# A change to a kernel

A Trainium2 kernel in Tile. Each change is traced through the code before it is run; then its result is given, and at the end why.

## The inputs

From the reference program:

~~~python
D_MODEL = 1024
BATCH = 1
SEQ = 128
DEPTH = 2
DEC_BATCH = 1
DEC_SEQ = 1024
PAST_LEN = 256
GRID_W = 64
N_MIXERS = 2
N_HYENA = (DEPTH + 1) // 2
N_MLA = DEPTH // 2
EPS = 1e-6
HY_WIDTH = D_MODEL
SHORT_CONV = 3
FILTER_BANDS = 16
FILTER_EMB = 1 + 2 * FILTER_BANDS
FILTER_HIDDEN = 64
FAST_DECAY_PCT = 0.3
SLOW_DECAY_PCT = 1.5
DECAY_TARGET = 1e-2
N_HEADS = 16
Q_LORA = 384
KV_LORA = 256
QK_NOPE = 64
QK_ROPE = 32
V_HEAD = 64
ROPE_THETA = 10000.0
Q_BLOCK = 128
MLA_IN = Q_LORA + KV_LORA + QK_ROPE + N_HEADS * V_HEAD
kernel_name = 'hybrid_hyena_mla_diffusion_step'
_drawn_inputs = setup_inputs
def setup_inputs(seed: int = 0) -> dict:
    key = jax.random.key(seed)
    ks = iter(jax.random.split(key, 40))
    f32 = jnp.float32
    def nrm(shape, s=1.0):
        return jax.random.normal(next(ks), shape, f32) * s
    D = D_MODEL
    return {
        'x_prompt': nrm((BATCH, SEQ, D)),
        'x_sample': nrm((DEC_BATCH, DEC_SEQ, D)),
        'cache_ckv': nrm((DEC_BATCH, N_MLA, PAST_LEN, KV_LORA)),
        'cache_kpe': nrm((DEC_BATCH, N_MLA, PAST_LEN, QK_ROPE)),
        'c': nrm((DEC_BATCH, D)),
        'c_ctx': nrm((D,)),
        'norm_w': 1.0 + nrm((DEPTH, D), 0.02),
        'ada_w': nrm((DEPTH, D, 3 * D), 0.5 * D ** -0.5),
        'ada_b': nrm((DEPTH, 3 * D), 0.02),
        'hy_w_in': nrm((N_HYENA, D, 4 * HY_WIDTH), D ** -0.5),
        'hy_conv_w': nrm((N_HYENA, SHORT_CONV, 3 * HY_WIDTH), 0.5),
        'hy_conv_b': nrm((N_HYENA, 3 * HY_WIDTH), 0.02),
        'hy_f_w1': nrm((N_HYENA, FILTER_EMB, FILTER_HIDDEN), FILTER_EMB ** -0.5),
        'hy_f_b1': nrm((N_HYENA, FILTER_HIDDEN), 0.02),
        'hy_f_freq': 1.0 + nrm((N_HYENA, FILTER_HIDDEN), 0.1),
        'hy_f_w2': nrm((N_HYENA, FILTER_HIDDEN, FILTER_HIDDEN), FILTER_HIDDEN ** -0.5),
        'hy_f_b2': nrm((N_HYENA, FILTER_HIDDEN), 0.02),
        'hy_f_w3': nrm((N_HYENA, FILTER_HIDDEN, 2 * HY_WIDTH), FILTER_HIDDEN ** -0.5),
        'hy_f_bias': nrm((N_HYENA, HY_WIDTH), 0.1),
        'hy_w_out': nrm((N_HYENA, HY_WIDTH, D), HY_WIDTH ** -0.5),
        'mla_w_in': nrm((N_MLA, D, MLA_IN), D ** -0.5),
        'mla_q_norm': 1.0 + nrm((N_MLA, Q_LORA), 0.02),
        'mla_w_qb': nrm((N_MLA, Q_LORA, N_HEADS * (QK_NOPE + QK_ROPE)), Q_LORA ** -0.5),
        'mla_kv_norm': 1.0 + nrm((N_MLA, KV_LORA), 0.02),
        'mla_w_kvb': nrm((N_MLA, KV_LORA, N_HEADS * (QK_NOPE + V_HEAD)), KV_LORA ** -0.5),
        'mla_w_o': nrm((N_MLA, N_HEADS * V_HEAD, D), (N_HEADS * V_HEAD) ** -0.5),
        'final_norm': 1.0 + nrm((D,), 0.02),
    }
def setup_inputs(seed=0):
    import zlib
    import numpy as np
    out = dict(_drawn_inputs(seed))
    spreads = {}
    factors = {'cache_ckv': 8.0,
     'cache_kpe': 8.0,
     'norm_w': 2.977,
     'hy_conv_b': 8.0,
     'hy_f_b1': 8.0,
     'hy_f_freq': 8.0,
     'hy_f_b2': 8.0,
     'hy_f_bias': 3.347,
     'mla_q_norm': 8.0,
     'mla_kv_norm': 7.321,
     'final_norm': 7.588}
    for name, (base, spread) in spreads.items():
        noise = np.random.default_rng([zlib.crc32(name.encode()), seed]).standard_normal(out[name].shape)
        drawn = base * np.exp(spread * noise) if base else spread * noise
        out[name] = __import__('jax').numpy.asarray(drawn.astype(out[name].dtype))
    for name, factor in factors.items():
        out[name] = (out[name] * factor).astype(out[name].dtype)
    return out
~~~

## The kernel

This version passes the check below. Parts that the changes do not touch are left out, as marked.

~~~python
import math
import numpy as np
import concourse.bacc as bacc
import concourse.bass as bass
import concourse.tile as tile
from concourse import mybir
from concourse.bass_utils import run_bass_kernel_spmd
F32 = mybir.dt.float32
F32R = mybir.dt.float32r
AF = mybir.ActivationFunctionType
ALU = mybir.AluOpType
AX = mybir.AxisListType
PSUM = bass.MemoryType.PSUM
DRAM = bass.MemoryType.DRAM
P = 128
D = 1024
# ... lines 17 to 26 left out
LAST = ()
# ... lines 28 to 31 left out
EV = lambda k, c: False
AK = 4, 2
K4B = 3
GB = 2
HP = ()
W_LO = "dve"
FK, FB, FN = 4, 1, 256
ORDER = """tm0 qm sm1 th0 tm1 sm0 tl0 fm qe sx1 th1 sm2 fx tm2 ql th2 a0 sx0 tm4 sx2 se2 sm3 se0 tl1 sm4 tl2 sx3 th4 se1 sm5 tm3 a1 th3 sx4 sx5 se5 tl4 se3
qm qe qm qm tl3 qe qe a2 r a4 ql a3 ql ql se4 ec et"""
AO = [int(s[1]) for s in ORDER.split() if s[0] == "a"]
# ... lines 42 to 48 stand in the diff
NT = 9
T = NT * P
EPS = 1e-6
NH = 16
QL, KVL, NOPE, ROPE, VH = 384, 256, 64, 32, 64
SCALE = 1.0 / math.sqrt(NOPE + ROPE)
RT = math.sqrt(0.5)
C1 = math.cos(math.pi / 8)
TN = math.tan(math.pi / 8)
TWO_PI = 2.0 * math.pi
# ... lines 59 to 63 left out
NK = 1408
C_COND, C_NORM, C_ADAB, C_CW, C_CB, C_QN, C_DC, C_FB = 0, 16, 32, 64, 136, 160, 163, 171
N_COLS = C_FB + 8
class K:
    def __init__(self, nc, tc, a):
        self.nc, self.tc, self.a = nc, tc, a
        self.V, self.S, self.G, self.PE = nc.vector, nc.scalar, nc.gpsimd, nc.tensor
    def pool(self, name, bufs=1, space=None, side=None):
        kw = {} if space is None else {"space": space}
        return self.tc.tile_pool(name=name, bufs=bufs, side=side, reuse_waits="tile", **kw)
    def hi(self, eng, out, src):
        if eng == "act":
            self.S.activation(out, src, AF.Copy)
        elif eng == "pool":
            self.G.tensor_scalar(out, src, 1.0, 0.0, ALU.mult, ALU.add)
        else:
            self.V.tensor_copy(out, src)
    def lo(self, eng, out, src, hi):
        e = self.V if eng == "dve" else self.G
        e.tensor_tensor(out, src, hi.bitcast(F32), ALU.subtract)
    def tt(self, out, x, y, op, eng=None):
        (eng or self.V).tensor_tensor(out, x, y, op)
    def stt(self, out, x, s, y, op1, op0=ALU.mult):
        self.V.scalar_tensor_tensor(out, x, s, y, op0, op1)
    def ada_chunk(self, layer, o, n, pool, ps, kk, bufs):
        pt = ps.tile([P, 512], F32, name="ada_ps", tag=self.ada_tag, bufs=self.nada)[:, 0:n]
# ... lines 90 to 101 left out
    def ada_turn(self, layer, m, o, n, ev, ps):
        pt = ps.tile([P, 512], F32, name="ada_ps", tag=self.ada_tag, bufs=self.nada)[:, 0:n]
# ... lines 104 to 107 left out
        bias = self.cols[:, c + b:c + e].unsqueeze(2).broadcast_to([P, e - b, 2])
# ... lines 109 to 115 left out
        pt = ps.tile([P, 512], F32, name="ada_ps", tag=self.ada_tag, bufs=self.nada)[:, 0:n]
        self.PE.matmul(pt[0:2, :], self.sel, ev, start=True, stop=True)
        row = pool.tile([2, n], F32, name="ada_row", tag="ada_row", bufs=1)
# ... lines 119 to 129 left out
        self.S.activation(junk, src, AF.Square, accum_out=ss)
        sd = pool.tile([P, 1], F32, name="sd_" + tag, tag="sd_" + tag)
        self.S.activation(sd, ss, AF.Sqrt, bias=self.eps, scale=1.0 / n)
# ... lines 133 to 135 left out
    def norm(self, xs, ys, pool, eng=None):
# ... lines 137 to 147 left out
        pt = ps.tile([P, 512], F32, name=tag, tag=tag, bufs=bufs)
# ... lines 149 to 194 left out
    def filters(self, pool, ps, hs):
# ... lines 196 to 214 left out
        top, low = slice(0, 64), slice(64, P)
# ... lines 216 to 221 left out
        pool, ps, hs = q["fpool"], q["ps"], q["hs"]
# ... lines 223 to 262 left out
        pt = ps.tile([P, 512], F32, name="sf_ps", tag="sf_ps", bufs=self.nsf)
# ... lines 264 to 267 left out
        tt, stt, A_, S_ = self.tt, self.stt, ALU.add, ALU.subtract
# ... lines 269 to 304 left out
    def dft_tile(self, k0, ab, q):
        pool, fh, fl = q["pool"], q["fch"], q["fcl"]
        hi = pool.tile([P, 3, 256], F32R, name="ab_hi")
        lo = pool.tile([P, 3, 256], F32R, name="ab_lo")
        self.hi("act", hi[:, 0:2], ab)
        self.lo("dve", lo[:, 0:2], ab, hi[:, 0:2])
        pt = q["ps"].tile([P, 2, 256], F32, name="df_ps", tag="df_ps", bufs=2)
# ... lines 312 to 392 left out
    def hyena_group(self, g, q):
        nc, pool, ps = self.nc, q["pool"], q["ps"]
# ... lines 395 to 398 left out
        q.update(E=E, O=O, SP=SP, T=Tt, g=g)
# ... lines 400 to 411 left out
        pt = ps.tile([P, 512], F32, name="sf_ps", tag="sf_ps", bufs=self.nsf)
        self.PE.transpose(pt[:, 0:P], v[:, 1025:1153], self.ident)
        self.S.copy(SP[:, 0:P], pt[:, 0:P])
        def emit(k0, ab):
            pt = self.dft_tile(k0, ab, q)
            pr = pool.tile([P, 2, P], F32, name="pr_o")
# ... lines 418 to 423 left out
        pt = ps.tile([P, 2, 256], F32, name="df_ps", tag="df_ps", bufs=2)
# ... lines 425 to 430 left out
        pp = pool.tile([P, 2, P], F32, name="pr_p", bufs=1)
        self.product(pt, True, q, pp)
        nc.sync.dma_start(q["PP"][g], pp)
    def gate_group(self, g, q, y=None):
        nc = self.nc
        x0 = self.conv_in(g, q)
        gt = q["early"].tile([P, 1153], F32, name="cv", bufs=3)
# ... lines 438 to 453 left out
    def load_const(self, pool, name, n, stage, tag="cst", step=256, queue=None, bufs=2):
# ... lines 455 to 459 left out
        hi = pool.tile([P, n], F32R, name=name + "_h", bufs=1)
        lo = pool.tile([P, n], F32R, name=name + "_l", bufs=1)
# ... lines 462 to 468 left out
    def inverse(self, g, q):
        nc, pool, ps = self.nc, q["pool"], q["ps"]
# ... lines 471 to 485 left out
        tt, stt = self.tt, self.stt
# ... lines 487 to 493 left out
        def two(t, i, j):
# ... lines 495 to 517 left out
        pt = ps.tile([P, 2, 256], F32, name="iv_ps", tag="iv_ps", bufs=3)
# ... lines 519 to 527 left out
        self.tt(y, y, xg, ALU.mult, self.G if g in YG else None)
    def load_w(self, src, pool, ncol, tag, bufs, raw_bufs=2, hi_eng="act", lo_eng="dve", lo_bufs=None, step=2, tag_raw="w_raw", size=None, stage=None):
        kt = src.shape[1]
        size = size or ncol
        h = pool.tile([P, kt, size], F32R, name=tag + "_h", tag=tag + "_h", bufs=bufs)[:, :, 0:ncol]
        l = pool.tile([P, kt, size], F32R, name=tag + "_l", tag=tag + "_l", bufs=lo_bufs or bufs)[:, :, 0:ncol]
        for k in range(0, kt, step):
            n = min(step, kt - k)
            raw = (stage or pool).tile([P, step, size], F32, name=tag_raw, tag=tag_raw, bufs=raw_bufs)[:, :, 0:ncol]
            self.nc.sync.dma_start(raw[:, :n], src[:, k:k + n, :])
            self.hi(hi_eng, h[:, k:k + n], raw[:, :n])
            self.lo(lo_eng, l[:, k:k + n], raw[:, :n], h[:, k:k + n])
        return h, l
# ... lines 541 to 544 left out
    def run(self):
        nc, tc, a = self.nc, self.tc, self.a
        with tc.tile_pool(name="small", bufs=1) as small, tc.tile_pool(name="dram", bufs=1, space=DRAM) as dr:
# ... lines 548 to 567 left out
    def hyena(self):
        nc, a, dr = self.nc, self.a, self.dr
# ... lines 570 to 574 left out
        hy = tc.alloc_tile_pool(name="hy", bufs=1, side="left", reuse_waits="tile")
        early = tc.alloc_tile_pool(name="early", bufs=1, side="left", reuse_waits="tile")
        ips = tc.alloc_tile_pool(name="ips", bufs=1, space=PSUM, reuse_waits="tile")
        self.hT, self.lT = hT, lT = [], []
        for c in range(3):
            hT.append(hy.tile([P, 8, 384], F32R, name=f"hT{c}"))
            lT.append(hy.tile([P, 8, 384], F32R, name=f"lT{c}"))
# ... lines 582 to 589 left out
        with self.pool("hsp", side="right") as hp:
            hs = hp.tile([P, T], F32R, name="hs")
            q.update(hs=hs)
            with self.pool("fp", 2, side="right") as fp, self.pool("ap", side="right") as ap, \
# ... lines 594 to 613 left out
                pts = [[ips.tile([P, 384], F32, name="ip_ps", tag="ip_ps", bufs=3) for _ in range(3)],
                       [ps.tile([P, 512], F32, name="sf_ps", tag="sf_ps", bufs=3)[:, 0:384] for _ in range(3)]]
                A = self.small.tile([P, 8, 2], F32, name="ada_A0")
                B = m0[:, 0:8, :]
# ... lines 618 to 669 left out
        with self.pool("pc", side="right") as pc, self.pool("pb1", 1, side="right") as pool, \
# ... lines 671 to 678 left out
            last = q["dft"][LAST] if LAST else q["last"]
# ... lines 680 to 712 left out
        lh = tc.alloc_tile_pool(name="lh", bufs=1, side="left", reuse_waits="tile")
        lhh, lhl = [], []
        for g in range(8):
            lhh.append(lh.tile([P, T], F32R, name=f"lhh{g}"))
            lhl.append(lh.tile([P, T], F32R, name=f"lhl{g}"))
# ... lines 718 to 721 left out
        A = self.small.tile([P, 8, 2], F32, name="ada_A1")
        self.ada_mod(1, m1, A, slice(0, 8))
        return lh, lhh, lhl, wp, wo, gd, (A, m1[:, 0:8, :])
    def w_out(self, px, wp, ps, lhh, lhl, wo, gd, A, B):
        nc, a = self.nc, self.a
        wo.append(self.load_w(a["w_out"][1], px, 512, "wo1", 1, raw_bufs=WRB, step=1))
        gb = self.load_gate(px, gd, "gb0")
        for tiles in WT:
            xs = [self.load_x(px, t, XB) for t in tiles]
            for h in range(2):
                o = slice(512 * h, 512 * h + 512)
                for x, t in zip(xs, tiles):
                    pt = ps.tile([P, 512], F32, name="wo_ps", tag="wo_ps", bufs=4)
                    self.mm3(pt, lhh, lhl, slice(P * t, P * t + P), *wo[h], 8)
                    tm = px.tile([P, 512], F32, name="wo_t", tag="wo_t", bufs=1)
                    self.tt(tm, pt, gb[:, 1 if t == 8 else 0, o], ALU.mult)
                    self.tt(x[:, o], x[:, o], tm, ALU.add, self.G)
            for x, t in zip(xs, tiles):
                nc.sync.dma_start(self.x1d[t], x)
            for i in range(0, len(tiles), 2):
                self.norm_mod(xs[i:i + 2], tiles[i:i + 2], px, ps, A, B, lhh, lhl)
    def split_t(self, ps, srcs, o, hT, lT, k, scale=None):
        n = len(srcs) * P
        pt = ps.tile([P, 512], F32, name="nm_ps", tag="nm_ps", bufs=3)
        for i, s in enumerate(srcs):
            self.PE.transpose(pt[:, P * i:P * i + P], s, self.ident)
        h, l = hT[:, k, o:o + n], lT[:, k, o:o + n]
        if scale is None:
            self.hi("act", h, pt[:, :n])
            self.lo("dve", l, pt[:, :n], h)
        else:
            self.S.activation(h, pt[:, :n], AF.Copy, scale=scale)
            self.V.scalar_tensor_tensor(l, pt[:, :n], scale, h.bitcast(F32), ALU.mult, ALU.subtract)
    def mla(self, lh, hT, lT, wp, wo, gd, AB):
        tc, dr = self.tc, self.dr
        GD = [dr.tile([P, T], F32, name=f"gate{k}") for k in range(8)]
        OG = [dr.tile([P, T], F32, name=f"og{k}") for k in range(8)]
        with self.pool("mcs", space=PSUM) as ps:
            with self.pool("wox", side="right") as px:
                self.w_out(px, wp, ps, hT, lT, wo, gd[0], *AB)
                self.mla_gate(0, px, ps, hT, lT, GD, 1)
# ... lines 763 to 789 stand in the diff
                    self.lo("dve", l, pt[:, :P * n], h)
                for h in range(1, 4):
                    self.mla_gate(h, wpool, ps, hT, lT, GD, 2)
                    if h == 1:
                        self.load_kq(m, "wk", 0, "act", "dve")
                        self.load_kq(m, "wq", 0, "act", "dve")
            lh.release()
            with self.pool("at") as at:
                self.attend(at, m)
                k4p.release()
                with self.pool("aw") as pool:
                    m["pool"] = pool
                    for last in self.attention(m):
                        if last:
                            wkq.release()
                            md.release()
                            e = self.out_load()
                    self.out_t(OG, e["pool"], ((0, 512),), *e["o"], "pool", "pool")
            self.mla_out(ps, OG, e, gd[1])
            e["pool"].release()
    def mla_in(self, pool, wpool, ps, hT, lT, m):
        nc, a = self.nc, self.a
        qnh, qnl, ckh, ckl, kp = m["qnh"], m["qnl"], m["ckh"], m["ckl"], m["kp"]
        qkv = pool.tile([P, NT, 672], F32, name="qkv", bufs=1)
        for h in range(2):
            wh, wl = self.load_w(a["wm_a"][h], wpool, 336, "wm", 2, raw_bufs=2, step=1, tag_raw="wm_raw")
            for t in range(NT):
                pt = ps.tile([P, 512], F32, name="wo_ps", tag="wo_ps", bufs=4)
                self.mm3(pt[:, :336], hT, lT, slice(P * t, P * t + P), wh, wl, 8)
                self.S.copy(qkv[:, t, 336 * h:336 * h + 336], pt[:, :336])
        kvr = pool.tile([P, KVL], F32, name="kvr", bufs=1)
        nc.sync.dma_start(kvr, a["kv_norm"].partition_broadcast(P))
        rt = pool.tile([P, 2, 8, ROPE], F32, name="rope_k", bufs=1)
        nc.sync.dma_start(rt, a["rope_k"])
        rq, ck = [], []
        for t in range(NT):
            r = self.rstd(pool, qkv[:, t, 0:QL], QL, "q")
            self.V.tensor_scalar(qkv[:, t, 0:QL], qkv[:, t, 0:QL], r, None, ALU.mult)
# ... lines 828 to 831 left out
        nc.sync.dma_start(a["s_kpe"], qkv[:, 8, QL + KVL:672])
        for g in range(3):
# ... lines 834 to 837 left out
            for k in range(2):
                self.split_t(ps, [qkv[:, t, QL + P * k:QL + P * k + P] for t in tiles],
                             512 * g if g < 2 else 1280, ckh, ckl, k)
        cc = pool.tile([P, 2, KVL], F32, name="c_ckv", bufs=1)
        nc.sync.dma_start(cc, a["c_ckv"].rearrange("(t p) c -> p t c", p=P))
        for k in range(2):
            self.split_t(ps, [cc[:, t, P * k:P * k + P] for t in range(2)], 1024, ckh, ckl, k)
        nc.sync.dma_start(kp[:, 8:10, :], a["c_kpe"].rearrange("(t p) c -> p t c", p=P))
        self.V.tensor_copy(kp[:, 10, :], qkv[:, 8, QL + KVL:672])
        x = qkv[:, 0:8, QL + KVL:672]
        t1 = pool.tile([P, 8, ROPE], F32, name="rk1", bufs=1)
        t2 = pool.tile([P, 8, ROPE], F32, name="rk2", bufs=1)
        self.tt(t1, x, rt[:, 0], ALU.mult)
        for o in (0, 16):
            for s in range(2):
                d, f = o + 8 * s, o + 8 * (1 - s)
                self.tt(t2[:, :, d:d + 8], x[:, :, f:f + 8], rt[:, 1, :, d:d + 8], ALU.mult)
        self.tt(kp[:, 0:8, :], t1, t2, ALU.add)
    def mla_gate(self, h, pool, ps, hT, lT, GD, bufs):
        wh, wl = self.load_w(self.a["wm_g"][h], pool, 256, "wm", bufs, raw_bufs=2, step=1, tag_raw="wm_raw",
                             size=336 if h else 256)
        for o in range(0, T, 384):
            for i in range(2):
                w = slice(P * i, P * i + P)
                pt = ps.tile([P, 512], F32, name="wo_ps", tag="wo_ps", bufs=4)[:, :384]
                for k in range(8):
                    for s, (a, b) in enumerate(((wh, hT), (wl, hT), (wh, lT))):
                        self.PE.matmul(pt, a[:, k, w], b[k][:, o:o + 384], start=s == 0 and k == 0, stop=s == 2 and k == 7)
                g = pool.tile([P, 384], F32, name="gsil", bufs=GB)
                self.S.activation(g, pt, AF.Silu)
                (self.nc.sync if h else self.nc.scalar).dma_start(GD[2 * h + i][:, o:o + 384], g)
    def attend(self, at, m):
# ... lines 870 to 887 stand in the diff
    def proj(self, m, w, kt, o, xh, xl, xo, n):
        pt = m["ps"].tile([P, 512], F32, name=PJ[0], tag=PJ[0], bufs=PJ[1])
        c = slice(xo, xo + n)
        wh, wl = w
        for s, (x, y) in enumerate(((wh, xh), (wl, xh), (wh, xl))):
# ... lines 893 to 917 stand in the diff
        pt = m["ps"].tile([P, 512], F32, name=VJ[0], tag=VJ[0], bufs=VJ[1])
        for s, (x, w) in enumerate(((ckh, wh), (ckh, wl), (ckl, wh))):
            for k in range(2):
                self.PE.matmul(pt[:, :256], x[:, k, P * t:P * t + P], w[:, k, 256:512], start=s == 0 and k == 0, stop=s == 2 and k == 1)
        yield
        pv = pt[:, :256].rearrange("p (j d) -> p j d", d=VH)
        self.hi("act", V[:, t, :, 0:VH], pv)
# ... lines 925 to 949 stand in the diff
        order = (0, 2, 1, 3)
        def start(n):
# ... lines 952 to 967 stand in the diff
                    pass
        m["fin"] = None
# ... lines 970 to 980 stand in the diff
            for G in range(4):
                for ci in range(4):
                    yield G == 3 and ci == 3
                    todo = [[], [], [], []]
                    nxt = None
                    if ci < 3 or G < 3:
                        nxt, work = start(4 * G + ci + 1)
                        for x, w in zip(QX[ci], work):
                            todo[x].append(w)
                    if ci == 3 and G < 3:
                        for x in (1, 3):
                            todo[x] += [self.k_proj(m, x // 2, b) for b in range(3)]
                    if ci == 2:
                        pp = self.prompt(m, nxt)
                    for x in PX[ci]:
# ... lines 996 to 1001 stand in the diff
                            self.load_kq(m, ("wk", "wq")[x // 3], G + 1, "pool", "pool")
                        u = nx
                    cur = nxt
                if G < 3:
                    now(self.v_proj(m, t) for t in range(11))
        self.finish(m, "fm")
        self.finish(m, "fx")
    def steps(self, m, u, nx):
        begun = [[], []]
        def begin():
            w = u["todo"].pop(0)
# ... lines 1013 to 1015 left out
            begun[0].append(w)
        def go_on(part):
            if begun[part]:
                w = begun[part].pop(0)
                next(w, None)
                if part == 0:
                    begun[1].append(w)
        for s in ORDER.split():
# ... lines 1024 to 1028 left out
            elif not u:
                pass
            elif what[0] != "q":
                self.step(m, u, what, n)
            elif what != "qm":
                go_on(int(what == "ql"))
            elif u["todo"]:
                begin()
        if nx:
            sm = nx["sm"]
            for b in (1, 2):
                self.tt(sm[:, :, 0], sm[:, :, 0], sm[:, :, b], ALU.add, self.G)
        while u and (u["todo"] or any(begun)):
# ... lines 1042 to 1044 left out
    def step(self, m, u, what, n):
        pool, ps, gt, j = m["pool"], m["ps"], u["gt"], u["j"]
        if what == "tm":
            pt = ps.tile([P, 512], F32, name="nm_ps", tag="nm_ps", bufs=3)
            for i in range(4):
                self.PE.transpose(pt[:, P * i:P * i + P], u["p"][i % 2][n // 2][:, P * (2 * (n % 2) + i // 2):P * (2 * (n % 2) + i // 2) + P], self.ident)
            u[n] = [pt] + [pool.tile([P, 512], F32R, name="pt_" + x, bufs=PTN) for x in "hl"]
        elif what == "th":
            self.hi("act", u[n][1], u[n][0])
        elif what == "tl":
            self.lo("dve", u[n][2], u[n][0], u[n][1])
        elif what == "a":
            first, final = AO[0], AO[-1]
            if n == first:
                u["po"] = ps.tile([P, 512], F32, name="av_ps", tag="av_ps", bufs=1)
            for s in range(2):
                for e in range(2):
                    self.PE.matmul(u["po"][:, :256], m["V"][:, 2 * n + e, j, :], u[n][1 + s][:, 256 * e:256 * e + 256],
                                   start=n == first and e + s == 0, stop=n == final and e + s == 2)
        elif what == "r":
            if not u["odd"]:
                m["rr"] = pool.tile([P, 2, P], F32, name="rr", bufs=2)
            r = u["sm"][:, :, 3:4]
            self.V.reciprocal(r, u["sm"][:, :, 0:1])
            self.G.tensor_copy(m["rr"][:, :, VH * u["odd"]:VH * u["odd"] + VH], r.broadcast_to([P, 2, VH]))
        elif what == "ec":
            if not u["odd"]:
                m["ot"], m["ov"] = (pool.tile([P, 256], F32, name=n, bufs=1) for n in ("ot", "ov"))
            self.half(m["ov"], u["po"][:, :256], u["odd"])
# ... lines 1074 to 1080 stand in the diff
        x, y = slice(64, 128), slice(0, 64)
        if not odd:
            x, y = y, x
        self.S.copy(ov[x], po[y])
    def halves(self, out, po, ov, odd):
        x = slice(64, 128) if odd else slice(0, 64)
        self.tt(out[x], po[x], ov[x], ALU.add)
    def finish(self, m, what):
        if not m["fin"]:
            return
        pt, ot, g, rr, out = m["fin"]
        if what == "fm":
            for i in range(2):
                self.PE.transpose(pt[:, P * i:P * i + P], rr[:, i], self.ident)
        else:
            ov = m["ov"]
            self.S.copy(ov, pt)
            self.tt(g, ov, g, ALU.mult, self.G)
            self.tt(g, ot, g, ALU.mult, self.G)
            self.nc.gpsimd.dma_start(out, g)
            m["fin"] = None
# ... lines 1102 to 1118 stand in the diff
                              accum_out=sm[:, j:j + 1])
        yield
        yield
        pt = ps.tile([P, 512], F32, name="nm_ps", tag="nm_ps", bufs=3)
        for j in range(4):
            self.PE.transpose(pt[:, P * j:P * j + P], p[:, P * j:P * j + P], self.ident)
        yield
        h, l = (pool.tile([P, 512], F32R, name="pt_" + x, bufs=PTN) for x in "hl")
# ... lines 1127 to 1133 stand in the diff
        yield
        po = ps.tile([P, 512], F32, name="nm_ps", tag="nm_ps", bufs=3)
        for j in range(4):
            for s, x in enumerate((h, l)):
# ... lines 1138 to 1144 stand in the diff
        yield
        for odd in range(2):
            self.halves(ot, heads(po)[:, 2 * odd:2 * odd + 2], ov, odd)
        yield
        for i in range(2):
            self.PE.transpose(po[:, P * i:P * i + P], rr[:, i], self.ident)
        yield
        yield
        self.tt(g, po[:, :256].rearrange("p (i c) -> p i c", c=P), g, ALU.mult)
        self.tt(g, ot, g, ALU.mult, self.G)
        for i in range(2):
            self.nc.sync.dma_start(m["OG"][2 * c["G"] + i][:, T - P:T], g[:, i])
    def score(self, m, c, what, i, b):
# ... lines 1158 to 1190 stand in the diff
                d += w
            self.hi(hi, oh[:, k, :n], x)
            self.lo(lo, ol[:, k, :n], x, oh[:, k, :n])
    def mla_out(self, ps, OG, e, gd):
        nc, a = self.nc, self.a
        with self.pool("ew", 2, side="left") as pool:
            with self.urgent():
                gb = self.load_gate(pool, gd, "gb1")
                ws = e["w"] + [self.load_w(a["w_o"][1], pool, 512, "wo1", 1, raw_bufs=2, step=1)]
            fin = pool.tile([P, D], F32, name="fin", bufs=1)
            nc.sync.dma_start(fin, a["fin_norm"].partition_broadcast(P))
            for tiles, parts in ((range(4), None), ((8, 4, 5), ((1024, P), (512, 256))), ((6, 7), ((768, 256),))):
                if parts:
                    oh, ol = (pool.tile([P, 8, 384], F32R, name=n) for n in ("oh", "ol"))
                    self.out_t(OG, pool, parts, oh, ol, "act", "dve")
# ... lines 1206 to 1209 left out
                for t in tiles:
                    x = pool.tile([P, D], F32, name="x_in", bufs=6)
                    nc.sync.dma_start(x, self.x1d[t])
                    xs.append((x, pool.tile([P, 2], F32, name="e_ss", bufs=6)))
                for h in range(2):
                    o = slice(512 * h, 512 * h + 512)
                    for i, t in enumerate(tiles):
                        x, ss = xs[i]
                        pt = ps.tile([P, 512], F32, name="wo_ps", tag="wo_ps", bufs=4)
                        self.mm3(pt, *o8, slice(P * i, P * i + P), *ws[h], 8)
                        tm = pool.tile([P, 512], F32, name="wo_t")
                        self.tt(tm, pt, gb[:, 1 if t == 8 else 0, o], ALU.mult)
                        self.tt(x[:, o], x[:, o], tm, ALU.add)
                        self.S.activation(tm, x[:, o], AF.Square, accum_out=ss[:, h:h + 1])
                for (x, ss), t in zip(xs, tiles):
                    self.tt(ss[:, 0:1], ss[:, 0:1], ss[:, 1:2], ALU.add)
                    self.S.activation(ss[:, 0:1], ss[:, 0:1], AF.Sqrt, bias=self.eps, scale=1.0 / D)
# ... lines 1227 to 1232 left out
def _constants():
# ... lines 1234 to 1240 left out
    low = m < 64
# ... lines 1242 to 1256 left out
    low = p < 64
# ... lines 1258 to 1260 left out
    i = np.where(low, -2 * np.sin(t0), -2 * np.sin(t8))
    i[0] = np.cos(np.pi * m[0])
    sg = np.where(low, 1, -1)
    r, i = np.concatenate([r, sg * r], 1), np.concatenate([i, sg * i], 1)
    ic = [r / n, i / n]
    for k0 in range(1, 8):
        t = ang(k0, m, p)
        ic.append(np.concatenate([-np.sin(t), np.cos(t), np.sin(t)], 1) * (2 / n))
    out["ic"] = np.concatenate(ic, 1).astype(f32)
# ... lines 1270 to 1273 left out
    out["ip"] = (np.concatenate([r, i], 1) / 256).astype(f32)
    z = []
    for L in (1024, 128):
# ... lines 1277 to 1279 left out
        z.append(np.concatenate([t, np.cos(bands * w), -np.sin(bands * w)], 1).T)
    out["zemb"] = np.ascontiguousarray(np.concatenate(z, 1)).astype(f32)
# ... lines 1282 to 1285 left out
    out["trow"] = np.concatenate([ts, tp])
    out["ident"] = np.eye(P, dtype=f32)
    sel = np.zeros((P, 2), f32)
    for g in range(4):
        for c in range(2):
            sel[32 * g + c, c] = 1
    out["sel"] = sel
    inv = f32(10000.0) ** (-np.arange(0, 16, 2, dtype=f32) / f32(16))
    tok = np.arange(1024)
    ar = (tok // 64).astype(f32)[:, None] * inv
    ac = (tok % 64).astype(f32)[:, None] * inv
    cs = np.concatenate([np.cos(ar), np.cos(ar), np.cos(ac), np.cos(ac)], 1).astype(f32)
# ... lines 1298 to 1308 stand in the diff
def _ktiles(w, cols):
    k, n = w.shape
    return np.ascontiguousarray(w.reshape(k // P, P, n // cols, cols).transpose(2, 1, 0, 3))
def _layout(i):
    k = _constants()
    out = {n: v for n, v in k.items() if n[0] != "_"}
    cond = np.stack([_columns(i["c"][0]), _columns(i["c_ctx"])], 2).reshape(P, 16)
    cw = i["hy_conv_w"][0].reshape(3, 24, P).transpose(2, 1, 0).reshape(P, 72)
    out["cols"] = np.ascontiguousarray(np.concatenate(
        [cond, _columns(i["norm_w"][0]), _columns(i["norm_w"][1]),
         _columns(i["ada_b"][0][:2048]), _columns(i["ada_b"][1][:2048]), cw, _columns(i["hy_conv_b"][0]),
         _columns(i["mla_q_norm"][0]), _columns(k["_decay"]), _columns(i["hy_f_bias"][0])], 1))
    out["xs"], out["xp"] = i["x_sample"][0], i["x_prompt"][0]
    out["ada_w"] = np.stack([_ktiles(i["ada_w"][l], 256) for l in range(2)])
    out["ada_gb"] = np.ascontiguousarray(i["ada_b"][:, 2048:])
    out["w_in"] = _ktiles(i["hy_w_in"][0], P)
    out["f_w1"], out["f_w2"], out["f_w3"] = i["hy_f_w1"][0], i["hy_f_w2"][0], i["hy_f_w3"][0]
    out["f_cols"] = np.ascontiguousarray(np.stack([i["hy_f_freq"][0], i["hy_f_b1"][0], i["hy_f_b2"][0]], 1))
    out["w_out"] = _ktiles(i["hy_w_out"][0], 512)
    wi = i["mla_w_in"][0]
    by_pair = [0, 2, 1, 3]
    wg = np.ascontiguousarray(wi[:, 672:].reshape(D, 4, 4, VH)[:, :, by_pair]).reshape(D, D)
# ... lines 1331 to 1337 stand in the diff
             wk[..., NOPE:].reshape(KVL, 4, 256)]
    out["w_kvb"] = _ktiles(np.concatenate(parts, 2).reshape(KVL, 2048), 512)
    out["w_o"] = _ktiles(np.ascontiguousarray(i["mla_w_o"][0].reshape(4, 4, VH, D)[:, by_pair]).reshape(D, D), 512)
    out["kv_norm"], out["fin_norm"] = i["mla_kv_norm"][0], i["final_norm"]
    out["c_ckv"], out["c_kpe"] = i["cache_ckv"][0, 0], i["cache_kpe"][0, 0]
    return {n: np.ascontiguousarray(v) for n, v in out.items()}
OUTS = {"y_p": (P, D), "y_s": (1024, D), "s_ckv": (P, KVL), "s_kpe": (P, ROPE)}
def kernel(**inputs):
    arrays = _layout({n: np.asarray(v) for n, v in inputs.items()})
# ... lines 1347 to 1353 left out
    return (r["y_p"].reshape(1, P, D), r["y_s"].reshape(1, 1024, D),
            r["s_ckv"].reshape(1, 1, P, KVL), r["s_kpe"].reshape(1, 1, P, ROPE))
~~~

## The check

Each version is built for the chip and then run in the instruction-level simulator with its race detector on. The run must end, and the outputs must be finite and agree with the reference within bounds. A version can fail by a data race, a semaphore race, a deadlock, NaN or inf, wrong values, a read of memory that it has not written, or a refusal by the build. The simulator fills memory that was never written with NaN and refuses most reads of bytes that still belong to an earlier tile. Tile gives a tile its slot at its first write; tiles of one tag take their slots in the order in which the code first writes them, while other ready work may be reordered; a deadlock over slots is found when the kernel is built. The race detector takes semaphore waits and drains, with what follows from them, as order. Queue order serves between TensorE's matmuls and transposes, except in the row-tile case below; on another engine it does not order a compute instruction's write after an earlier compute instruction's read, whatever the distance. It also counts as data races, when nothing orders them, two engines on one PSUM bank and 32-partition quadrant, reads included; two matmuls from different row tiles of one tiling mode into one bank and quadrant; and two Pool instructions in which different Q7 cores both read or both write the same 16 partitions, the cores being counted from each operand's start partition. A wait on an engine's compute instruction covers its earlier compute instructions. Most reads of SBUF or PSUM bytes last written under another tensor's name are refused, padding included.

## Change 1, to the kernel above

~~~diff
--- before.py
+++ after.py
@@ -42,7 +42,7 @@
 PB = 3, 3, 3
 PTN = 4
 MS = "PE", "DVE", "Activation"
-QX = (0, 1, 1), (0, 1, 1), (0, 1, 1), (0, 2, 2)
+QX = (0, 1, 1), (0, 1, 1), (0, 1, 1), (0, 0, 1)
 PX = (), (), (3,), (0, 0, 1)
 PJ = "wo_ps", 4
 VJ = "nm_ps", 3
@@ -763,27 +763,26 @@
             wp.release()
             md = tc.alloc_tile_pool(name="md", bufs=1, side="right", reuse_waits="tile")
             m = dict(qnh=md.tile([P, 3, T], F32R, name="qnh"), qnl=md.tile([P, 3, T], F32R, name="qnl"),
-                     ckh=md.tile([P, 2, NK], F32R, name="ckh"), ckl=md.tile([P, 2, NK], F32R, name="ckl"),
-                     kp=md.tile([P, 11, ROPE], F32, name="kp"), GD=GD, OG=OG, ps=ps)
+                     ckh=md.tile([P, 2, NK], F32R, name="ckh"), ckl=md.tile([P, 2, NK], F32R, name="ckl"), GD=GD, OG=OG, ps=ps)
             with self.pool("mww", side="left") as wpool:
+                m["kp"] = wpool.tile([P, 11, ROPE], F32, name="kp")
                 with self.pool("mw", side="left") as pw:
                     self.mla_in(pw, wpool, ps, hT, lT, m)
                 wkq = tc.alloc_tile_pool(name="wkq", bufs=1, side="right", reuse_waits="tile")
                 m["wpool"] = wkq
                 k4p = tc.alloc_tile_pool(name="k4p", bufs=1, side="right", reuse_waits="tile")
                 m["kr"] = [k4p.tile([P, NK], F32R, name="kr" + x) for x in "hl"]
-                k2 = k4p.tile([P, 11, 2, ROPE], F32, name="k2")
-                x, y = (v.rearrange("p t (a s i) -> p t a s i", a=2, s=2) for v in (m["kp"], k2[:, :, 1]))
-                self.G.tensor_copy(k2[:, :, 0], m["kp"])
-                self.G.tensor_copy(y[:, :, :, 0], x[:, :, :, 1])
-                self.G.tensor_scalar(y[:, :, :, 1], x[:, :, :, 0], -1.0, None, ALU.mult)
+                k2 = k4p.tile([P, 11, ROPE], F32, name="k2")
+                x = m["kp"].rearrange("p t (a s i) -> p t a s i", a=2, s=2)
+                y = k2.rearrange("p t (s a i) -> p t s a i", a=2, s=2)
+                for i in range(2):
+                    self.G.tensor_copy(y[:, :, i], x[:, :, :, i])
                 for c in range(0, 11, 4):
                     n = min(4, 11 - c)
                     pt = ps.tile([P, 512], F32, name="nm_ps", tag="nm_ps", bufs=3)
                     for i in range(n):
-                        k4 = k4p.tile([P, 2, 2 * ROPE], F32, name="k4", bufs=K4B)
-                        x = k2[:, c + i].rearrange("p e r -> p (e r)")
-                        self.V.tensor_copy(k4, x.unsqueeze(1).broadcast_to([P, 2, 2 * ROPE]))
+                        k4 = k4p.tile([P, 4, ROPE], F32, name="k4", bufs=K4B)
+                        self.V.tensor_copy(k4, k2[:, c + i].unsqueeze(1).broadcast_to([P, 4, ROPE]))
                         self.PE.transpose(pt[:, P * i:P * i + P], k4.rearrange("p j r -> p (j r)"), self.ident)
                     h, l = (x[:, P * c:P * c + P * n] for x in m["kr"])
                     self.hi("act", h, pt[:, :P * n])
@@ -870,18 +869,21 @@
         nc, a, ps = self.nc, self.a, m["ps"]
         kT = [at.tile([P, 4, NK], F32R, name=f"kT{i}") for i in range(2)]
         qT = [[at.tile([P, 4, 256 + P * b], F32R, name=f"qT{b}{i}") for i in range(2)] for b in range(2)]
+        rT = [[at.tile([P, 256 + P * b], F32R, name=f"rT{b}{i}") for i in range(2)] for b in range(2)]
         V = at.tile([P, 11, 4, P], F32R, name="Vt")
-        m.update(kT=kT, qT=qT, V=V)
-        for j in (0, 2, 1, 3):
-            r = slice(64 * (j // 2), 64 * (j // 2) + 64)
-            for i, (x, y) in enumerate(zip(kT, m["kr"])):
-                x, y = x[r, j, :], y[r, :].bitcast(F32)
-                if j:
-                    nc.gpsimd.dma_start(x.bitcast(F32), y)
-                elif i:
-                    self.S.copy(x, y)
-                else:
-                    self.V.tensor_copy(x, y)
+        m.update(kT=kT, qT=qT, rT=rT, V=V)
+        for j, i in ((0, 0), (0, 1), (2, 0), (2, 1), (1, 0), (3, 0), (1, 1), (3, 1)):
+            r = self.quad(j ^ i)
+            x, y = kT[1][r, j, :], m["kr"][i][r, :].bitcast(F32)
+            if j + i > 2 or j == 1:
+                nc.gpsimd.dma_start(x.bitcast(F32), y)
+            elif i:
+                self.S.copy(x, y)
+            else:
+                self.V.tensor_copy(x, y)
+    @staticmethod
+    def quad(j):
+        return slice(32 * j, 32 * j + 32)
     def load_kq(self, m, what, G, hi, lo):
         w, n = (self.a["w_kvb"], 512) if what == "wk" else (self.a["w_qb"], 384)
         m[what] = self.load_w(w[G], m["wpool"], n, what, 1, raw_bufs=1, hi_eng=hi, lo_eng=lo, step=1)
@@ -893,25 +895,22 @@
             for k in range(kt):
                 self.PE.matmul(pt[:, :n], x[:, k, o:o + P], y[:, k, c], start=s == 0 and k == 0, stop=s == 2 and k == kt - 1)
         return pt
-    def pair_out(self, pt, n, hi, lo, o, jh, scale=None):
-        rows = ((slice(0, 64), jh + 2), (slice(64, 128), jh))
-        for r, j in rows:
-            if scale is None:
-                self.hi("act", hi[r, j, o:o + n], pt[r, :n])
-            else:
-                self.S.activation(hi[r, j, o:o + n], pt[r, :n], AF.Copy, scale=scale)
-        yield
-        for r, j in rows:
-            h, l = hi[r, j, o:o + n], lo[r, j, o:o + n]
-            if scale is None:
-                self.lo("dve", l, pt[r, :n], h)
-            else:
-                self.stt(l, pt[r, :n], scale, h.bitcast(F32), ALU.subtract)
-    def k_proj(self, m, pr, b):
+    def k_proj(self, m, pr, b, first=False):
         o, n = 512 * b, 384 if b == 2 else 512
         pt = self.proj(m, m["wk"], 2, P * pr, m["ckh"], m["ckl"], o, n)
         yield
-        yield from self.pair_out(pt, n, *m["kT"], o, pr)
+        A, B = m["kT"]
+        rows = ((slice(0, 64), slice(64, P), pr + 2), (slice(64, P), slice(0, 64), pr))
+        for r, _, j in rows:
+            self.hi("act", A[r, j, o:o + n], pt[r, :n])
+        yield
+        for r, x, j in rows:
+            h = A[r, j, o:o + n]
+            self.lo("dve", A[x, j, o:o + n], pt[r, :n], h)
+            if first:
+                self.G.tensor_copy(B[r, j, o:o + n], h)
+            else:
+                self.nc.sync.dma_start(B[r, j, o:o + n].bitcast(F32), h.bitcast(F32))
     def v_proj(self, m, t):
         wh, wl = m["wk"]
         ckh, ckl, V = m["ckh"], m["ckl"], m["V"]
@@ -925,25 +924,52 @@
         yield
         self.lo("dve", V[:, t, :, VH:P], pv, V[:, t, :, 0:VH])
     def q_proj(self, m, c, part, first=False):
-        n, qh, ql = c["n"], c["qh"], c["ql"]
+        n, A, B = c["n"], c["qA"], c["qB"]
         pt = self.proj(m, m["wq"], 3, (256, 0, 128)[part], m["qnh"], m["qnl"], c["q0"], n)
         yield
+        top, low = slice(0, 64), slice(64, P)
         if part:
-            yield from self.pair_out(pt, n, qh, ql, 0, part - 1, SCALE)
+            rows = ((top, low, part + 1), (low, top, part - 1))
+            for r, _, j in rows:
+                self.S.activation(A[r, j, :n], pt[r, :n], AF.Copy, scale=SCALE)
+            yield
+            for r, x, j in rows:
+                h = A[r, j, :n]
+                if first and part == 1:
+                    self.S.activation(A[x, j, :n], pt[r, :n], AF.Copy, scale=SCALE)
+                else:
+                    self.nc.sync.dma_start(A[x, j, :n].bitcast(F32), h.bitcast(F32))
+                self.stt(B[r, j, :n], pt[r, :n], SCALE, h.bitcast(F32), ALU.subtract)
             return
-        for i in range(2):
-            x = m["pool"].tile([P, 384], F32, name=f"rot{i}", bufs=1)[:, :n]
-            self.S.copy(x, pt[:, :n])
-            for r in range(0, P, 64):
-                y = r + 32 * i, r + 32 - 32 * i
-                if first:
-                    self.V.tensor_copy(x[y[1]:y[1] + 32], pt[y[0]:y[0] + 32, :n])
-                else:
-                    self.nc.sync.dma_start(x[y[1]:y[1] + 32], x[y[0]:y[0] + 32])
-            self.tt(x, x, c["rq"][:, :n], ALU.mult, None if first else self.G)
-            for r, j in ((slice(0, 64), i), (slice(64, P), i + 2)):
-                self.hi("act" if first else "pool", qh[r, j, :n], x[r])
-                self.lo("dve" if first else "pool", ql[r, j, :n], x[r], qh[r, j, :n])
+        xt, yt = (m["pool"].tile([P, 384], F32R, name=f"rot{i}", bufs=1)[:, :n] for i in range(2))
+        x, y = xt.bitcast(F32), yt.bitcast(F32)
+        e = slice(0, 256)
+        self.S.copy(x[:, e], pt[:, e])
+        if n > 256:
+            self.S.activation(x[:, 256:], pt[:, 256:n], AF.Copy, scale=SCALE)
+        for r, o in ((top, low), (low, top)):
+            if first:
+                self.V.tensor_copy(y[o, e], pt[r, e])
+            else:
+                self.S.copy(y[o, e], pt[r, e])
+        eng = self.V if first else self.G
+        for i, z in enumerate((x, y)):
+            self.tt(z[:, e], z[:, e], c["rq"][:, i], ALU.mult, eng)
+        self.tt(x[:, e], x[:, e], y[:, e], ALU.add, eng)
+        self.hi("act" if first else "pool", yt, x)
+        self.lo("dve" if first else "pool", xt, x, yt)
+        rd = [self.dr.tile([4, 2, 16, n], F32, name=f"rope{c['G']}_{c['q0']}_{i}") for i in range(2)]
+        for d, z in zip(rd, (y, x)):
+            for i in range(2):
+                self.nc.sync.dma_start(d[:, i], z[64 * i:64 * i + 64])
+        h, l = (d.rearrange("j s x c -> (j s x) c") for d in rd)
+        for j in (0, 2, 1, 3):
+            for i in range(2):
+                self.nc.sync.dma_start(B[self.quad(j ^ i), j, :n].bitcast(F32), h[self.quad(j)])
+            if j == 0:
+                for t, o in ((0, 0), (1, 64)):
+                    for r in (0, 64):
+                        self.nc.sync.dma_start(c["rl"][t][(r + o) % P:(r + o) % P + 64, :n].bitcast(F32), l[r:r + 64])
         yield
     def attention(self, m):
         nc, pool = self.nc, m["pool"]
@@ -952,16 +978,16 @@
             G, c = divmod(n, 4)
             q0 = 256 * c
             n = 384 if c == 3 else 256
-            qh, ql = m["qT"][c % 2]
-            gt = pool.tile([P, 2, 256], F32, name="gt", bufs=2)
-            for i in range(2):
-                nc.sync.dma_start(gt[:, i], m["GD"][2 * G + i][:, q0:q0 + 256])
-            rq = pool.tile([P, 384], F32, name="rope_q", bufs=1)
-            nc.sync.dma_start(rq[:, :n], self.a["rope_q"][:, q0:q0 + n])
-            c = dict(G=G, q0=q0, n=n, qh=qh, ql=ql, gt=gt, rq=rq)
+            qA, qB = m["qT"][c % 2]
+            rq = pool.tile([P, 2, 256], F32, name="rope_q", bufs=1)
+            nc.sync.dma_start(rq, self.a["rope_q"][:, :, q0:q0 + 256])
+            c = dict(G=G, q0=q0, n=n, qA=qA, qB=qB, rl=m["rT"][c % 2], gt=[], rq=rq)
             return c, [self.q_proj(m, c, p, G + q0 == 0) for p in range(3)]
+        def gate(c, i):
+            c["gt"].append(pool.tile([P, 256], F32, name=f"gt{i}", bufs=1))
+            nc.sync.dma_start(c["gt"][i], m["GD"][2 * c["G"] + i][:, c["q0"]:c["q0"] + 256])
         def unit(c, x):
-            return dict(c, j=order[x], odd=x % 2, last=x == 3, todo=[], p=[], mx=[])
+            return dict(c, j=order[x], odd=x % 2, last=x == 3, todo=[], p=[[None] * 3 for _ in range(2)])
         def now(work):
             for g in work:
                 for _ in g:
@@ -970,11 +996,11 @@
         with self.urgent():
             cur, work = start(0)
             now(work[:1])
-        now(self.k_proj(m, 0, b) for b in range(3))
+        now(self.k_proj(m, 0, b, True) for b in range(3))
         now(work[1:])
+        now(self.k_proj(m, 1, b) for b in range(3))
         u = unit(cur, 0)
         self.steps(m, None, u)
-        now(self.k_proj(m, 1, b) for b in range(3))
         now(self.v_proj(m, t) for t in range(11))
         ordered = {getattr(mybir.EngineType, e) for e in MS}
         with self.tc.manual_schedule(engines=ordered):
@@ -996,6 +1022,8 @@
                         todo[x].insert(0, pp)
                     for x in range(4):
                         u["todo"] = todo[x]
+                        if x % 2 == 0:
+                            gate(cur, x // 2)
                         nx = unit(cur, x + 1) if x < 3 else unit(nxt, 0) if nxt else None
                         self.steps(m, u, nx)
                         if ci == 2 and G < 3 and x in (0, 3):
@@ -1074,7 +1102,7 @@
         elif what == "et":
             self.halves(m["ot"], u["po"][:, :256], m["ov"], u["odd"])
             if u["odd"]:
-                m["fin"] = [u["po"][:, 256:512], m["ot"], gt[:, j % 2], m["rr"], m["OG"][2 * u["G"] + j % 2][:, u["q0"]:u["q0"] + 256]]
+                m["fin"] = [u["po"][:, 256:512], m["ot"], gt[j % 2], m["rr"], m["OG"][2 * u["G"] + j % 2][:, u["q0"]:u["q0"] + 256]]
         elif what in ("fm", "fx"):
             self.finish(m, what)
     def half(self, ov, po, odd):
@@ -1102,17 +1130,19 @@
     def prompt(self, m, c):
         pool, ps, kT = m["pool"], m["ps"], m["kT"]
         heads = lambda x: x.rearrange("p (j c) -> p j c", j=4)
-        qh, ql = (x[:, :, 256:384] for x in (c["qh"], c["ql"]))
+        qA, qB = (x[:, :, 256:384] for x in (c["qA"], c["qB"]))
         g = pool.tile([P, 2, P], F32, name="gp", bufs=1)
         for i in range(2):
             self.nc.sync.dma_start(g[:, i], m["GD"][2 * c["G"] + i][:, T - P:T])
         pt = ps.tile([P, 512], F32, name="wo_ps", tag="wo_ps", bufs=4)
         for j in range(4):
-            for s, (x, y) in enumerate(((qh, kT[0]), (qh, kT[1]), (ql, kT[0]))):
-                self.PE.matmul(pt[:, P * j:P * j + P], x[:, j, :], y[:, j, NK - P:NK], start=s == 0, stop=s == 2)
+            po, r = pt[:, P * j:P * j + P], self.quad(j)
+            for s, (x, y) in enumerate(((qA, kT[0]), (qB, kT[1]))):
+                self.PE.matmul(po, x[:, j, :], y[:, j, NK - P:NK], start=s == 0, stop=False)
+            self.PE.matmul(po, c["rl"][0][r, 256:384], kT[1][r, j, NK - P:NK], start=False, stop=True, tile_position=(32 * j, 0))
         yield
         mx, sm = (pool.tile([P, 4], F32, name=n + "p", bufs=1) for n in ("mx", "sm"))
-        p = pool.tile([P, 512], F32, name="pp", tag="pp")
+        p = pool.tile([P, 512], F32, name="pp", tag="pp", bufs=1)
         self.V.tensor_reduce(mx, heads(pt), AX.X, ALU.max, negate=True)
         for j in range(4):
             self.S.activation(p[:, P * j:P * j + P], pt[:, P * j:P * j + P], AF.Exp, bias=mx[:, j:j + 1],
@@ -1127,7 +1157,7 @@
         self.hi("act", h, pt)
         yield
         self.lo("dve", l, pt, h)
-        rr = pool.tile([P, 2, P], F32, name="rrp", bufs=1)
+        rr = pool.tile([P, 2, P], F32, name="rr", bufs=2)
         self.V.reciprocal(sm, sm)
         for i in range(2):
             self.G.tensor_copy(rr[:, i].rearrange("p (e d) -> p e d", d=VH), sm[:, i::2].unsqueeze(2).broadcast_to([P, 2, VH]))
@@ -1138,7 +1168,7 @@
                 self.PE.matmul(po[:, P * j:P * j + P], m["V"][:, NK // P - 1, j, :], x[:, P * j:P * j + P],
                                start=s == 0, stop=s == 1)
         yield
-        x = pool.tile([P, 512], F32, name="pp", tag="pp")
+        x = pool.tile([P, 512], F32, name="pp", tag="pp", bufs=1)
         ot, ov = (x[:, o:o + 256].rearrange("p (i c) -> p i c", c=P) for o in (0, 256))
         for odd in range(2):
             self.half(ov, heads(po)[:, 2 * odd:2 * odd + 2], odd)
@@ -1158,33 +1188,44 @@
         pool, j = m["pool"], c["j"]
         o, n = 512 * b, 256 if b == 2 else 512
         if what == "sm":
-            if len(c["p"]) == i:
-                c["p"].append([pool.tile([P, 256 if x == 2 else 512], F32, name=f"prob{x}", bufs=PB[x]) for x in range(3)])
-                c["mx"].append(pool.tile([P, 4], F32, name="mx", bufs=3))
-                if i == 0:
-                    c["sm"] = pool.tile([P, 2, 4], F32, name="sm", bufs=3)
-            pt = c["s", i, b] = m["ps"].tile([P, 512], F32, name="wo_ps", tag="wo_ps", bufs=4)
-            for s, (x, y) in enumerate(((c["qh"], m["kT"][0]), (c["qh"], m["kT"][1]), (c["ql"], m["kT"][0]))):
-                self.PE.matmul(pt[:, :n], x[:, j, P * i:P * i + P], y[:, j, o:o + n], start=s == 0, stop=s == 2)
+            if "sm" not in c:
+                c["sm"] = pool.tile([P, 2, 4], F32, name="sm", bufs=3)
+            pt = m["ps"].tile([P, 512], F32, name="wo_ps", tag="wo_ps", bufs=4)
+            if ("mx", i) not in c:
+                c["mx", i] = pool.tile([P, 4], F32, name="mx", bufs=3)
+            c["s", i, b] = pt[:, :n]
+            t = slice(P * i, P * i + P)
+            for s, (x, y) in enumerate(((c["qA"], m["kT"][0]), (c["qB"], m["kT"][1]))):
+                self.PE.matmul(pt[:, :n], x[:, j, t], y[:, j, o:o + n], start=s == 0, stop=False)
+            two = (2,) if b == 2 else (0, 1)
+            if all(("s", i, x) in c for x in two):
+                for e, b in enumerate(two):
+                    k = (j + 2 * e) % 4
+                    r, o = self.quad(k), 512 * b
+                    self.PE.matmul(c["s", i, b], c["rl"][e][r, t], m["kT"][1][r, k, o:o + n], start=False, stop=True,
+                                   tile_position=(32 * k, 0))
         elif what == "sx":
-            mx = c["mx"][i]
-            self.V.tensor_reduce(mx[:, b:b + 1], c["s", i, b][:, :n], AX.X, ALU.max)
+            mx = c["mx", i]
+            self.V.tensor_reduce(mx[:, b:b + 1], c["s", i, b], AX.X, ALU.max)
             if b == 2:
                 self.V.tensor_reduce(mx[:, 3:4], mx[:, 0:3], AX.X, ALU.max, negate=True)
         elif what == "se":
-            self.S.activation(c["p"][i][b], c["s", i, b][:, :n], AF.Exp, bias=c["mx"][i][:, 3:4],
-                              accum_out=c["sm"][:, i, b:b + 1])
+            c["p"][i][b] = pool.tile([P, n], F32, name=f"prob{b}", bufs=PB[b])
+            self.S.activation(c["p"][i][b], c["s", i, b], AF.Exp, bias=c["mx", i][:, 3:4], accum_out=c["sm"][:, i, b:b + 1])
     def out_load(self):
         tc = self.tc
         eo = tc.alloc_tile_pool(name="eo", bufs=1, side="right", reuse_waits="tile")
         e = dict(pool=eo)
-        e["w"] = [self.load_w(self.a["w_o"][0], eo, 512, "wo0", 1, raw_bufs=1, step=1, hi_eng="pool", lo_eng="pool")]
+        e["w"] = [self.load_w(self.a["w_o"][0], eo, 512, "wo0", 1, raw_bufs=2, step=1, hi_eng="pool", lo_eng="pool")]
         e["o"] = [eo.tile([P, 8, 512], F32R, name=f"o{i}") for i in range(2)]
         return e
     def out_t(self, OG, pool, parts, oh, ol, hi, lo):
         n = sum(w for _, w in parts)
         for k in range(8):
-            x = pool.tile([P, 512 if n == 512 else 384], F32, name="og_in", tag="og_in", bufs=2 if n == 512 else 3)[:, :n]
+            if n == 512:
+                x = pool.tile([P, 512], F32, name="og_in", tag="w_raw", bufs=2)
+            else:
+                x = pool.tile([P, 384], F32, name="og_in", bufs=3)[:, :n]
             d = 0
             for o, w in parts:
                 self.nc.sync.dma_start(x[:, d:d + w], OG[k][:, o:o + w])
@@ -1298,11 +1339,10 @@
     sn = np.concatenate([-np.sin(ar), np.sin(ar), -np.sin(ac), np.sin(ac)], 1).astype(f32)
     lay = lambda x: np.ascontiguousarray(x.reshape(8, P, 32).transpose(1, 0, 2))
     out["rope_k"] = np.stack([lay(cs), lay(sn)], 1)
-    one = np.ones((P, 32), f32)
-    cs = np.concatenate([cs, one])
     sn = np.concatenate([np.sin(x) for x in (ar, ar, ac, ac)], 1).astype(f32)
-    sn = np.concatenate([sn, 0 * one])
-    out["rope_q"] = np.tile(np.concatenate([cs, sn], 1).T, (2, 1)) * f32(SCALE)
+    sn = sn.reshape(-1, 2, 2, 8) * np.array([-1, 1], f32)[:, None]
+    lay = lambda x: np.repeat(x.transpose(2, 1, 3, 0).reshape(2, 1, 16, -1), 4, 1).reshape(P, -1)
+    out["rope_q"] = np.stack([lay(cs.reshape(-1, 2, 2, 8)), lay(sn)], 1) * f32(SCALE)
     return out
 def _columns(x):
     return x.reshape(-1, P).T
@@ -1331,7 +1371,7 @@
     out["wm_a"], out["wm_g"] = _ktiles(wi[:, :672], 336), _ktiles(wg, 256)
     wq = i["mla_w_qb"][0].reshape(QL, 4, 4, NOPE + ROPE)
     parts = [wq[:, :, [2, 0], :NOPE].reshape(QL, 4, P), wq[:, :, [3, 1], :NOPE].reshape(QL, 4, P),
-             wq[..., NOPE:].reshape(QL, 4, P)]
+             wq[..., NOPE:].reshape(QL, 4, 4, 2, 2, 8).transpose(0, 1, 4, 2, 3, 5).reshape(QL, 4, P)]
     out["w_qb"] = _ktiles(np.concatenate(parts, 2).reshape(QL, 1536), 384)
     wk = i["mla_w_kvb"][0].reshape(KVL, 4, 4, NOPE + VH)
     parts = [wk[:, :, [2, 0], :NOPE].reshape(KVL, 4, P), wk[:, :, [3, 1], :NOPE].reshape(KVL, 4, P),
~~~

### Trace

1. Hunks in order.
- `QX[3]` becomes (0,0,1): the next chunk's q_proj parts go to units 0,0,1.
- `kp` moves to `wpool`; `k2` shrinks to [P,11,32] in (s a i) order; `k4` is [P,4,32].
- `attend`: new `rT` tiles; the rope keys are copied into 32-row quads of `kT[1]`.
- `k_proj`: hi and lo go into A=`kT[0]` in opposite halves; hi is copied into B=`kT[1]`.
- `q_proj`: A=hi twice, B=lo plus rope hi; rope passes through DRAM tiles `rd`; `rot0/1` become F32R.
- `start`/`gate`: `rq` is [P,2,256]; `gt0`, `gt1` have bufs=1 and load at x=0 and x=2.
- k_proj(1) moves before the first `steps`; `gate` is called at x=0,2; `fin` uses `gt[j % 2]`.
- `prompt`: two full matmuls and one 32-row matmul per head; `pp` bufs=1; `rr` shares the tag with step "r".
- `score`: paired row-tile matmuls; `prob` allocated at "se".
- `out_load`/`out_t`: `og_in` shares `w_raw` with bufs=2.
- Constants `rope_q` and the `wq` rope columns are re-laid.

2. Key layout. `kr` row 32q+(s,a,i) is the same for each quad q. `r = self.quad(j ^ i)` gives head 0: hi quad 0, lo quad 1; head 2: hi 2, lo 3; head 1: hi 1, lo 0; head 3: hi 3, lo 2. k_proj pr=0 has rows (0:64, j=2) and (64:128, j=0). So B's nope hi sits in 64:128 for heads 0,1 and in 0:64 for heads 2,3, opposite the rope quads. All 128 rows of every head are written over columns 0:512, 512:1024, 1024:1408.

3. Query layout. part=1 writes heads 2 (top) and 0 (low); part=2 writes heads 3 and 1, matching `[2, 0]`, `[3, 1]`. qA·kT[0] = qhi·khi + qhi·klo. qB's nope rows hold lo against khi; quads j and j^1 both hold `h[self.quad(j)]`, against rope hi and rope lo. The third matmul uses rope lo against rope hi. All three terms are present.

4. Rotation. The wq rope column index is s·64+head·16+a·8+i, and `lay` gives the same (s, head, a, i) rows. `y[o, e] = pt[r, e]` swaps s. `x*cos + y*sn` with signs [-1, 1] gives x0·cos − x1·sin and x1·cos + x0·sin, as `rope_k` does. Prompt columns 256:384 get `scale=SCALE` only and are written in `x` before `hi(yt, x)` fills all n columns of `yt`. `rd[:, i]` ← rows 64i.. in (head, x) order, so `h` rows are (j s a i), matching `k2`'s (s a i).

5. Paired score matmuls. e=0: k=j, `rl[0]` quad j = head j lo, `kT[1][quad j, j]` = rope hi. e=1: k=j+2 mod 4; `rl[1]` is `l` shifted by 64, so quad k holds head k−2 = j; `kT[1][quad k, k]` is rope hi, which is head-independent. Is the third matmul issued before its "sx"? Assuming n=3i+b (the mapping is in left-out lines 1024 to 1028): sm1, sm0 (pair fires), sx1, sm2 (fires alone), sx0, sx2; sm3, sm4 (fires), sx3, sm5, sx4, sx5. Each max follows its group's end. The two row tiles write different `wo_ps` tiles, hence different banks; b=2 has a third tile. In "sm", `n` stays 512 for the pair.

6. Prompt scores. All four heads share one tile: `pt = ps.tile([P, 512] ... tag="wo_ps")`, 2 KiB, one bank, with `po = pt[:, P * j:P * j + P]`. The output covers all 128 partitions, so all four quadrants. Trips:
- j=0: two 128-row matmuls, then a 32-row one at `tile_position=(0, 0)`, columns 0:128.
- j=1: two full, then (32, 0), columns 128:256.
- j=2: (64, 0); j=3: (96, 0), columns 384:512.
These are four matmuls from different row tiles of the 32-row mode, into one bank and the same quadrants. The Trainium skill, "PSUM — Partial Sum Buffer", states that different row tiles may not access one bank at once and that software must synchronise them; it also says a different address in the same bank and quadrant still collides. What orders the j=0 and j=1 row-tile matmuls? They write disjoint columns and read disjoint operand rows, so there is no data dependency between them. Between them stand only two full-array matmuls in queue order, and the check's rule excludes queue order across row tiles. Tile gives two TensorE instructions on one bank of one tile queue order only. No printed line adds a wait or a drain. Whether the detector chains the order through the intervening full-array matmuls is not stated; as worded, the pair counts as a race. First occurrence: G=0, ci=2, x=3.

7. Values there: `start=s == 0` at j=1 clears the bank's bits after head 0's group is complete, and matmuls run in program order, so the sums stay intact. The finding of step 6 is a race, not wrong numbers.

8. Slots. `gt0`: written at x=0, read in `finish("fx")` early in unit x=2; the next write is at the next chunk's x=0, later in trace. `gt1`: written at x=2, read by "fx" in the next chunk's x=0, rewritten at its x=2. `fin` holds the old tile. `rr` bufs=2: step "r" allocates in even units and "fm" releases at the start of the next even unit. The prompt's `rr` is allocated after four yields from ci=2,x=3, so in ci=3,x=0; it is read by transposes after PX steps (0,0,1), by unit 1. Live at once: the prompt's and x=0's, with x=2's predecessor released by "fm" early. Two slots suffice, subject to left-out lines 1013 to 1015. `pp` bufs=1: `p` is last read by transposes before `x` is written.

9. Timing of `QX`. At ci=2 the work goes to units 0,1,1, before the prompt begins in unit 3. At ci=3 the next group's parts finish by unit 1, before `nx = unit(nxt, 0)` scores in x=3. k_proj pr=0 at x=1 overwrites heads 0,2, whose scores were traced in earlier units; the prompt's score matmuls were traced at ci=2. `qT[c % 2]` width 384 serves c=3.

10. Operands. `self.lo("dve", A[x...], pt[r], h)` has one PSUM input, one SBUF input at r, and its output in the other half; only one SBUF input, so no quadrant rule bites. DMAs bitcast F32R to F32, so no cast. Engine writes through `xt.bitcast(F32)` and F32R reads such as `tensor_copy(B, h)` may meet a builder check that the Trainium skill does not describe. Pool `tensor_copy(B[r], h)` keeps the same partitions. `w_raw` in `pool` "aw" is a separate pool from `eo`; both give bufs=2. Space: `rT` adds about 5 KiB per partition, offset by `kp`, `k2`, `gt`; the total cannot be formed.

11. Weighing. Layout, rotation and slots close. A build refusal over space or F32R handling is possible but not shown by printed lines. The four row-tile matmuls into the prompt's single bank occur on every schedule, and no printed line orders them. The forecast is a data race in `prompt`, with a pass possible if the intervening full-array matmuls count as order.

Verdict before the run: it fails with a data race (chance of passing: 36 in 100).

### Result

The version failed with a data race.

~~~text
PsumBankConflict: PSUM bank conflict (core 0): PE WRITE(wo_ps_11938) and the earlier PE WRITE(wo_ps_11938) both use PSUM bank 2, partitions 0-31, and nothing orders them: the earlier instruction is PE instruction #6053 and engine PE is only synchronized with PE instructions through #6030. PSUM collision: two Tensor Engine matmuls from different row tiles (stationary operands at SBUF partitions 0 and 32, tiling mode 32x128) write the same PSUM bank quadrant (partitions 0-127 and 0-127) without ordering. The PE array runs different row tiles of one tiling mode concurrently; on trn2 this is NRT error 1004 (PSUM_COLLISION) at 4 or more fp32 columns per matmul and silently wrong sums at 1-2 columns.
Prior Instruction I-11941 :  PE Matmult out=[dt.float32@wo_ps_11938_set:[[512, 128], [1, 128]]] in=[dt.float32r@kT1_10010_set+1280:[[5632, 32], [1, 128]], dt.float32r@rT10_10017_set+256:[[384, 32], [1, 128]]] start_tensor_calc=False stop_tensor_calc=True tile_size=(32, 128) tile_position=(0, 0) 
Current Instruction I-11944 :  PE Matmult out=[dt.float32@wo_ps_11938_set+128:[[512, 128], [1, 128]]] in=[dt.float32r@kT1_10010_set+182912:[[5632, 32], [1, 128]], dt.float32r@rT10_10017_set+12544:[[384, 32], [1, 128]]] start_tensor_calc=False stop_tensor_calc=True tile_size=(32, 128) tile_position=(32, 0) 
~~~

## Trying a fix

Step 6 already found this. The bank shared in the message is the prompt's one `wo_ps` tile: I-11941 is head 0 at `(0, 0)`, I-11944 head 1 at `(32, 0)`, offset 128. A repair needs one row tile per bank. `rl[1]` lets heads 2 and 3 use quads 0 and 1, so two banks suffice.

~~~diff
--- before.py
+++ after.py
@@ -1135,16 +1135,19 @@
         for i in range(2):
             self.nc.sync.dma_start(g[:, i], m["GD"][2 * c["G"] + i][:, T - P:T])
-        pt = ps.tile([P, 512], F32, name="wo_ps", tag="wo_ps", bufs=4)
+        pt = [ps.tile([P, 512], F32, name="wo_ps", tag="wo_ps", bufs=4)[:, :256] for _ in range(2)]
         for j in range(4):
-            po, r = pt[:, P * j:P * j + P], self.quad(j)
+            e, k = divmod(j, 2)
+            po, r = pt[k][:, P * e:P * e + P], self.quad(k)
             for s, (x, y) in enumerate(((qA, kT[0]), (qB, kT[1]))):
                 self.PE.matmul(po, x[:, j, :], y[:, j, NK - P:NK], start=s == 0, stop=False)
-            self.PE.matmul(po, c["rl"][0][r, 256:384], kT[1][r, j, NK - P:NK], start=False, stop=True, tile_position=(32 * j, 0))
+            self.PE.matmul(po, c["rl"][e][r, 256:384], kT[1][r, k, NK - P:NK], start=False, stop=True, tile_position=(32 * k, 0))
         yield
         mx, sm = (pool.tile([P, 4], F32, name=n + "p", bufs=1) for n in ("mx", "sm"))
         p = pool.tile([P, 512], F32, name="pp", tag="pp", bufs=1)
-        self.V.tensor_reduce(mx, heads(pt), AX.X, ALU.max, negate=True)
+        for i in range(2):
+            self.V.tensor_reduce(mx[:, i::2], pt[i].rearrange("p (e c) -> p e c", c=P), AX.X, ALU.max, negate=True)
         for j in range(4):
-            self.S.activation(p[:, P * j:P * j + P], pt[:, P * j:P * j + P], AF.Exp, bias=mx[:, j:j + 1],
+            o = P * (j // 2)
+            self.S.activation(p[:, P * j:P * j + P], pt[j % 2][:, o:o + P], AF.Exp, bias=mx[:, j:j + 1],
                               accum_out=sm[:, j:j + 1])
         yield
~~~

Heads 0 and 2 now use only row tile 0 in one bank, heads 1 and 3 only row tile 32 in another. Head 2 finds its low part in `rl[1]` quad 0, head 3 in quad 1, and the rope keys do not depend on the head. The prompt holds two `wo_ps` slots while `sm1` and `sm0` take two, which is exactly four; left-out lines of `steps` could upset that. A hidden fault in the later groups or in the values remains possible, but a pass is likelier. Chance of passing: 76 in 100.

The patched version passed the check.

The run confirms that one row tile per bank ends the race, that the values hold and that slots suffice; it was not run on a chip. The patch cures the fault. The words "A repair needs one row tile per bank" say too much: a wait between the two row tiles would also order them. It gives up one of four `wo_ps` slots and separate row tiles for the four heads. The slot count in the forecast rests partly on left-out lines of `steps`, as it says. No other printed place puts two row tiles into one bank.

## Why change 1 failed

The deciding rule comes from the message and from the Trainium skill, "PSUM — Partial Sum Buffer": different row tiles may not access one bank at once, and software must synchronise them. Tile gives two TensorE writes to one bank of one tile queue order only. The kernel before the change wrote the same one-bank tile with full-array matmuls only, where queue order serves.

On a chip an overlap at 128 columns means error 1004; whether this pair overlaps across two full-array matmuls is not shown (not run).

The trace in hindsight. Step 6 decided it, by the right cause and the same pair, j=0 and j=1. The result settles its doubt: for this check, full-array matmuls in between do not order the row tiles.

Step 8, "allocated after four yields": five yields precede the `rr` line.

Step 10, "`w_raw` in `pool` "aw" is a separate pool from `eo`": the 512-wide `out_t` call receives `e["pool"]`, which is `eo`, so `og_in` shares the two `w_raw` slots with `load_w`.

Step 5 guessed n=3i+b, and step 8 rested on left-out lines. The build accepted space, F32R writes and slots; the patched version differs from the failing one only in `prompt`, so no second fault stood.

To carry over. When a change adds matmuls with `tile_position` at different rows, list the PSUM tile each one writes: two row tiles of one mode into one bank and 32-partition quadrant need separate tiles, operands moved to one row tile, a wait or an explicit drain, since disjoint columns and full-array matmuls queued in between give no order in this check.
